# A change to a kernel

A Trainium2 kernel in raw Bass. Each change is traced through the code before it is run; then its result is given, and at the end why.

## The inputs

From the reference program:

~~~python
D_MODEL = 1024
BATCH = 1
SEQ = 512
DEPTH = 1
MEM_LEN = 256
CONV_WIDTH = D_MODEL // 2
CONV_K = 3
ATT_HEADS = 8
HEAD_DIM = 64
ATT_WIDTH = ATT_HEADS * HEAD_DIM
KV_GROUPS = 2
Q_PER_KV = ATT_HEADS // KV_GROUPS
KV_WIDTH = KV_GROUPS * HEAD_DIM
MIX_WIDTH = CONV_WIDTH + ATT_WIDTH
CMP_BLOCK = 32
CMP_STRIDE = 16
CMP_HIDDEN = 256
SLC_BLOCK = 64
N_SELECT = 16
WINDOW = 512
Q_BLOCK = 128
ROPE_THETA = 10000.0
X_HEADS = 4
X_HEAD_DIM = D_MODEL // X_HEADS
D_FF = -(-8 * D_MODEL // (3 * 256)) * 256
EPS = 1e-6
FORCE = 1e4
W_IN_COLS = 3 * CONV_WIDTH + ATT_WIDTH + 6 * KV_WIDTH + 3 * ATT_HEADS
DEPTH_2 = 2
N_HEADS = 16
N_KV_HEADS = 2
GROUP = N_HEADS // N_KV_HEADS
ROT_DIM = HEAD_DIM // 4
ROPE_THETA_2 = 500000.0
WINDOW_2 = 128
BLOCK = 128
CONV_CH = D_MODEL // 2
CONV_WIDTH_2 = 31
D_FF_2 = -(-(8 * D_MODEL) // (3 * 256)) * 256
Q_W = N_HEADS * HEAD_DIM
KV_W = N_KV_HEADS * HEAD_DIM
IN_W = Q_W + 2 * KV_W + 2 * CONV_CH + 2 * D_MODEL
_drawn_inputs = setup_inputs
def setup_inputs(seed=0):
    out = dict(first_inputs(seed))
    for name, value in second_inputs(seed + 1).items():
        if name != "x":
            out[name + "_2"] = value
    return out
def setup_inputs(seed=0):
    import zlib
    import numpy as np
    out = dict(_drawn_inputs(seed))
    spreads = {}
    factors = {'pe_kc': 4.572,
     'norm_mix_2': 8.0,
     'q_norm_2': 8.0,
     'k_norm_2': 8.0,
     'sinks_2': 8.0,
     'conv_b_2': 5.647,
     'conv_ln_g_2': 8.0,
     'conv_ln_b_2': 8.0,
     'norm_ffn_2': 4.779}
    for name, (base, spread) in spreads.items():
        noise = np.random.default_rng([zlib.crc32(name.encode()), seed]).standard_normal(out[name].shape)
        drawn = base * np.exp(spread * noise) if base else spread * noise
        out[name] = __import__('jax').numpy.asarray(drawn.astype(out[name].dtype))
    for name, factor in factors.items():
        out[name] = (out[name] * factor).astype(out[name].dtype)
    return out
~~~

## The kernel

This version passes the check below. Parts that the changes do not touch are left out, as marked.

~~~python
from contextlib import ExitStack
import concourse.bass as bass
from concourse import mybir
import numpy as np
F32 = mybir.dt.float32
F32R = mybir.dt.float32r
BF16 = mybir.dt.bfloat16
I32 = mybir.dt.int32
ALU = mybir.AluOpType
ACT = mybir.ActivationFunctionType
AX = mybir.AxisListType.X
P = 128
T = 512
D = 1024
DT = D // P
# ... lines 16 to 21 left out
LAYERS = 2
# ... lines 23 to 33 left out
UNITS = U_L + LAYERS * V_N
# ... lines 35 to 41 left out
LAYER_COLS = [("norm_mix", 8), ("norm_ffn", 8), ("q_norm", 1), ("k_norm", 1), ("sinks", 16),
# ... lines 43 to 49 left out
PACK_W = LAYER_BASE + LAYERS * LAYER_W + DT
# ... lines 51 to 64 left out
def build(nc, w, x, mem, pos, pack, tables, cmask, w2, wg, rope2, out):
    ctx = ExitStack()
    with ctx:
        def sem(name):
            return ctx.enter_context(nc.semaphore(name))
# ... lines 70 to 86 left out
        neg_sink = place("neg_sink", [P, LAYERS, 16])
# ... lines 88 to 93 left out
        h = place("h", [P, DT, T])
        act_at = [where[0]]
        y_ffn = place("y_ffn", [P, DT, T], F32, act_at)
        x_hi = place("x_hi", [P, DT, T], F32R)
        x_lo = place("x_lo", [P, DT, T], F32R)
# ... lines 99 to 145 left out
        memT = place("memT", [P, DT, MEM], F32, a)
        m_hi = place("m_hi", [P, DT, MEM], F32R, a)
        m_lo = place("m_lo", [P, DT, MEM], F32R, a)
        kx = place("kx", [P, DT, MEM], F32, a)
        vx = place("vx", [P, 2, D], F32, a)
        qx = place("qx", [P, DT, T], F32, a)
        yb = place("yb", [P, DT, T], F32, a)
# ... lines 153 to 168 left out
        sga = place("sga", [P, DT, T], F32, a)
        sgb = place("sgb", [P, DT, T], F32, a)
        o_hi = nc.alloc_sbuf_tensor_at("o_hi", [P, DT, T], F32R, offset=sg_at)
        o_lo = nc.alloc_sbuf_tensor_at("o_lo", [P, DT, T], F32R, offset=sg_at + DT * T * 4)
# ... lines 173 to 183 left out
        bank = ctx.enter_context(nc.psum_tensor("bank", [P, 8, T], F32))
# ... lines 185 to 192 left out
        raw_in = [sem(f"raw_in{s}") for s in range(SLOTS)]
        hi_ready, lo_ready, unit_done = sem("hi_ready"), sem("lo_ready"), sem("unit_done")
        x_in = [sem(f"x_in{k}") for k in range(5)]
        first_in, second_in, ident_in = sem("first_in"), sem("second_in"), sem("ident_in")
        first_gains_in, first_hi, first_lo = sem("first_gains_in"), sem("first_hi"), sem("first_lo")
        gains_in, out_done = sem("gains_in"), sem("out_done")
        const_ready, mask_ready = sem("const_ready"), sem("mask_ready")
        sq_ready, acc_ready, stat_done, std_ready, inv_ready, row_done, r_ready = (sem(n) for n in (
            "sq_ready", "acc_ready", "stat_done", "std_ready", "inv_ready", "row_done", "r_ready"))
        mem_hi, mem_lo = sem("mem_hi"), sem("mem_lo")
        pre_hi, pre_lo, h_ready, t_ready, y_ready = (sem(n) for n in (
            "pre_hi", "pre_lo", "h_ready", "t_ready", "y_ready"))
        NORM_MIX, NORM_MEM, NORM_MIXP, NORM_X, NORM_XP, NORM_F, NORM_FP, NORM_L = range(8)
        half_done = sem("half_done")
# ... lines 207 to 214 left out
        Y_BEFORE, H_BEFORE, H_LAYERS = (0, 8, 18), (0, 8, 24), 40
# ... lines 216 to 238 left out
        def sum_result_squares(pool, n):
            for k in range(1, 6):
                pool.wait_ge(sq_ready, squares_before(n) + k + 1)
                pool.wait_ge(acc_ready if k > 1 else stat_done, n * 7 + k - 1 if k > 1 else nth(n))
                pool.tensor_tensor(acc[:, :], sq[:, 0, :] if k == 1 else acc[:, :], sq[:, k % 2, :],
                                   ALU.add).then_inc(acc_ready, 3 if k == 5 else 1)
        def sum_squares(pool, n, width=T):
            for k in range(1, 8):
# ... lines 247 to 251 left out
                pool.tensor_tensor(acc[:, 0:width], sq[:, 0, 0:width] if k == 1 else acc[:, 0:width], sq[:, k % 2, 0:width],
                                   ALU.add).then_inc(acc_ready, 1)
# ... lines 254 to 312 left out
        def pre_norm_lo(dve, i, k, gain, layer=None):
            dve.wait_ge(pre_hi, pre_before(i) + k + 1)
            dve.scalar_tensor_tensor(out=x_lo[:, k, :], in0=h[:, k, :], scalar=col(gain, k, layer),
                                     in1=x_hi[:, k, :], op0=ALU.mult, op1=ALU.subtract).then_inc(pre_lo, 1)
# ... lines 317 to 369 left out
        def third_unit(pe, u, norm, before=0):
# ... lines 371 to 379 left out
        def linear_halves(pe, us, pre, q, n, norm):
# ... lines 381 to 383 left out
            for half in range(2):
                for k in range(8):
                    pe.wait_ge(pre_lo, pre_before(pre) + 8 * half + k + 1)
# ... lines 387 to 390 left out
                            mm.then_inc(unit_done, 1)
                    if half == 0 and k == 0:
                        half_columns(pe, n, 1)
                    if half == 0 and k == 2:
                        half_rows(pe, n, 1)
            pe.wait_ge(y_ready, Y_BEFORE[q] + 10)
            third_unit(pe, us[2], norm, 4)
        def tokens_major(pe, u, hi, lo, blocks, c0, n, bank_of):
            wh, wl = ki(w_hi, u.slot), ki(w_lo, u.slot)
            for b_ in blocks:
                bk, at = bank_of(b_)
                dst = bank[:, bk, at:at + n]
                for k in range(8):
                    xh, xl = hi[:, k, b_ * P:(b_ + 1) * P], lo[:, k, b_ * P:(b_ + 1) * P]
                    pe.matmul(dst, xh, wh[:, k, c0:c0 + n], start=(k == 0), stop=False)
                    pe.matmul(dst, xl, wh[:, k, c0:c0 + n], start=False, stop=False)
                    mm = pe.matmul(dst, xh, wl[:, k, c0:c0 + n], start=False, stop=(k == 7))
            return mm
        def units(eng, first, count, layer, body):
            turns = count // SLOTS
            if turns >= 2:
                with eng.Fori(0, turns) as i:
                    for s in range(SLOTS):
                        body(Unit(first + s, layer, i), s, i)
            else:
# ... lines 416 to 421 stand in the diff
            return j if i is None else i * SLOTS + j
        def pick(t, j, i):
            return t[:, j, :] if i is None else t[:, bass.ds(i * SLOTS + j, 1), :].rearrange("p o t -> p (o t)")
        def ffn_up_act(act, first, call, layer, ahead=False):
            def body(u, j, i):
                n = tile_of(j, i) + call * FT
                g, up = bank[:, 2 * u.slot, :], bank[:, 2 * u.slot + 1, :]
                if not ahead:
                    split_hi(act, Unit(u.n0 + SLOTS, layer, i))
                act.wait_ge(gu_scaled, n * 2 + 1)
                act.activation(silu[:, :], g, ACT.Silu).then_inc(silu_done, 1)
                act.wait_ge(f_ready, n + 1)
                act.activation(pick(f_hi, j, i), up, ACT.Copy).then_inc(f_hi_done, 1)
                if ahead and j < FT - 1:
                    split_hi(act, Unit(u.n0 + SLOTS + 1, layer, i))
            units(act, first, FT, layer, body)
        def ffn_up_dve(dve, first, norm, call, layer, ahead=False):
            def body(u, j, i):
                n = tile_of(j, i) + call * FT
                g, up = bank[:, 2 * u.slot, :], bank[:, 2 * u.slot + 1, :]
                dve.wait_ge(unit_done, u.n + 1)
                dve.wait_ge(r_ready, nth(norm) + 1)
                dve.tensor_tensor(g, g, rbc[:, :], ALU.mult).then_inc(gu_scaled, 1)
                dve.tensor_tensor(up, up, rbc[:, :], ALU.mult).then_inc(gu_scaled, 1)
                if not ahead:
# ... lines 447 to 453 left out
                    split_lo(dve, Unit(u.n0 + SLOTS + 1, layer, i))
            units(dve, first, FT, layer, body)
        def ffn_pe(pe, first, pre, norm, call, layer):
            us = [Unit(first + s, layer) for s in range(3)]
            if layer is None:
                linear_halves(pe, us, pre, 1, NORM_XP, norm)
            else:
                linear_joined(pe, us, lambda k: pe.wait_ge(pre_lo, pre_before(pre) + k + 1), norm)
            def body(u, j, i):
                pe.wait_ge(f_lo_done, tile_of(j, i) + call * FT + 1)
                linear(pe, u)
            units(pe, first + 3, FT - 3, layer, body)
            down = first + FT
            if layer is None:
                down_halves(pe, down)
                return
            with pe.Fori(0, 2) as i:
                for g in range(2):
                    for part in range(3):
                        u = Unit(down + g * 3 + part, layer)
                        n = i * 6 + u.n
                        if g == 0:
                            pe.wait_ge(f_lo_done, call * FT + (FT if part == 2 else FT - 2))
                        pe.wait_ge(lo_ready, n + 1)
                        ks = range(8 * part, min(8 * part + 8, FT))
# ... lines 479 to 484 stand in the diff
                for part in range(3):
                    u = Unit(down + g * 3 + part)
                    if g == 0:
                        pe.wait_ge(f_lo_done, FT if part == 2 else FT - 2)
                    if (g, part) == (3, 0):
                        pe.wait_ge(y_ready, Y_BEFORE[2] + 4)
                    pe.wait_ge(lo_ready, u.n + 1)
                    ks = range(8 * part, min(8 * part + 8, FT))
                    if g < 3:
                        for m in range(2):
                            for k in ks:
                                mm = products(pe, u, m, k - 8 * part, k, g % 2, k == 0, k == FT - 1, f_hi, f_lo)
                        mm.then_inc(unit_done, 1)
                        continue
                    for half in range(2):
                        for m in range(2):
                            for k in ks:
                                mm = products(pe, u, m, k - 8 * part, k, g, k == 0, k == FT - 1, f_hi, f_lo, HT,
                                              to=2 + 2 * half + m, at=half * HT)
                                if half and part == 2 and (m, k) == (0, 18):
                                    half_columns(pe, NORM_FP, 0)
                            if half and m:
                                mm.then_inc(unit_done, 1)
                            elif part == 2:
                                mm.then_inc(half_done, 1)
                            if half and part == 2 and m == 0:
                                half_rows(pe, NORM_FP, 0)
        block = ctx.enter_context(nc.Block())
        @block.sync
        def _(sp):
            sp.dma_start(w_raw[:, 0, 0:QUARTER], w[0, :, 0:QUARTER]).then_inc(first_in, 16)
            sp.dma_start(w_raw[:, 0, QUARTER:HALF], w[0, :, QUARTER:HALF]).then_inc(second_in, 16)
            sp.dma_start(w_raw[:, 0, HALF:], w[0, :, HALF:]).then_inc(raw_in[0], 16)
            sp.dma_start(gains[:, FIRST_GAINS:], pack[:, FIRST_GAINS:]).then_inc(gains_in, 16)
            sp.dma_start(ident[:, :], tables[:, 0:P]).then_inc(ident_in, 16)
            sp.dma_start(perm[:, :], tables[:, P:2 * P]).then_inc(ident_in, 16)
            sp.dma_start(w_raw[:, 1, :], w[1]).then_inc(raw_in[1], 16)
            sp.wait_ge(first_in, 16)
            sp.dma_start(pos_i[:, :], pos.to_broadcast([P, T])).then_inc(first_in, 16)
            sp.wait_ge(ident_in, 32)
            sp.dma_start(stage[:, 0:6 * P], cmask).then_inc(ident_in, 16)
            sp.dma_start(w_raw[:, 2, :], w[2]).then_inc(raw_in[2], 16)
            sp.dma_start(w2_s[:, :, :, :].rearrange("p a m d -> p (a m d)"), w2).then_inc(ident_in, 16)
            sp.dma_start(wg_s[:, :], wg).then_inc(ident_in, 16)
            with sp.Fori(1, UNITS // SLOTS) as i:
                for s in range(SLOTS):
                    sp.wait_ge(lo_ready, i * SLOTS + (s - 2))
                    sp.dma_start(w_raw[:, s, :], w[bass.ds(i * SLOTS + s, 1)].rearrange("o p c -> (o p) c"))\
                      .then_inc(raw_in[s], 16)
# ... lines 534 to 543 stand in the diff
            "square_r_ready", "fill_half", "fill_out", "hi_half", "lo_half"))
        setup_step, sin_ready = sem("setup_step"), sem("sin_ready")
        GATE_SPLIT, SINKS_NEGATED = 9, 10
        rot_done, rope_cos, rope_sin, rope_done, kx_ready = (sem(n) for n in (
            "rot_done", "rope_cos", "rope_sin", "rope_done", "kx_ready"))
        xf_ready, xc_hi_ready, xc_lo_ready, xf_pe, hid_ready, hid_turned, hc_ready = (sem(n) for n in (
            "xf_ready", "xc_hi_ready", "xc_lo_ready", "xf_pe", "hid_ready", "hid_turned", "hc_ready"))
        kc_step, vc_done, kc_rope, kcm_ready, kcm_dup, vblk_ready = (
            sem(n) for n in ("kc_step", "vc_done", "kc_rope", "kcm_ready", "kcm_dup", "vblk_ready"))
        conv_step, csq_ready, cstat_done, cstd_ready, cinv_ready, crow_done, cn_ready, mix_hi, mix_lo = (sem(n) for n in (
            "conv_step", "csq_ready", "cstat_done", "cstd_ready", "cinv_ready", "crow_done", "cn_ready", "mix_hi", "mix_lo"))
        c_sub, c_sum, c_w = sem("cmp_sub"), sem("cmp_sum"), sem("cmp_weight")
        j_s, j_max, j_neg, j_exp, j_rec, j_w, j_t, j_pta, j_ptd, j_pv, j_o = (sem("job_" + n) for n in (
            "scores", "max", "neg", "exp", "recip", "weight", "turned", "turned_copied_act",
            "turned_copied_dve", "pv", "out"))
        ao_sq, ao_std, ao_inv, ao_n, ao_t = (sem("attn_norm_" + n) for n in ("squares", "std", "inv", "scaled", "turned"))
        JOBS = QB * 8
        root_step, ROOT_STEPS = sem("root_step"), 3
        csq_added = sem("conv_squares_added")
        root_cols = [jcol[:, c:c + QB] for c in (10, 26, 42)]
        def inverse_root(pool):
            x_, y_, t_ = root_cols
            for n in range(ROOT_STEPS):
                pool.wait_ge(root_step, 4 * n + 3)
                pool.tensor_tensor(t_, y_, y_, ALU.mult).then_inc(root_step, 1)
                pool.wait_ge(root_step, 4 * n + 4)
                pool.tensor_tensor(t_, t_, x_, ALU.mult).then_inc(root_step, 1)
                pool.wait_ge(root_step, 4 * n + 5)
                pool.tensor_scalar(t_, t_, -0.5, 1.5, ALU.mult, ALU.add).then_inc(root_step, 1)
# ... lines 573 to 610 left out
        def rope_dve(dve, r):
# ... lines 612 to 617 left out
            dve.tensor_tensor(rope_tile(r), ctmp[:, r % 2, :], rot, ALU.add).then_inc(rope_done, 1)
# ... lines 619 to 642 left out
        def mixer1_pe(pe):
# ... lines 644 to 706 left out
            def compress_unit(kv, part):
                u = Unit((6, 9)[kv] + part)
                pe.wait_ge(lo_ready, u.n + 1)
                for k in range(8):
                    c, dst = 8 * part + k, bank[0:WINDOWS, 2 * kv, 0:2 * P]
# ... lines 712 to 893 left out
        def mixer1_act(act):
# ... lines 895 to 1070 left out
            for k in range(MEM_EARLY, DT):
# ... lines 1072 to 1077 left out
        def mixer1_dve(dve):
            dve.wait_ge(first_hi, 1)
            dve.tensor_tensor(quarter_of(w_lo, 0), quarter_of(w_raw, 0), quarter_of(w_hi, 0), ALU.subtract).then_inc(first_lo, 1)
            pre_norm_lo(dve, 0, 0, "mix_pre")
            dve.wait_ge(hi_half, 1)
            dve.tensor_tensor(quarter_of(w_lo, 1), quarter_of(w_raw, 1), quarter_of(w_hi, 1), ALU.subtract).then_inc(lo_half, 1)
            for k in range(1, DT):
                if k == 3:
                    split_lo_part(dve, Unit(0), 1, 0)
                pre_norm_lo(dve, 0, k, "mix_pre")
# ... lines 1088 to 1096 left out
            dve.tensor_scalar(sinT[:, :], ang, 1 / (2 * np.pi), ROUNDER, ALU.mult, ALU.add).then_inc(setup_step, 1)
            dve.wait_ge(setup_step, 3)
            dve.tensor_scalar(sinT[:, :], sinT[:, :], -ROUNDER, None, ALU.add).then_inc(setup_step, 1)
            for n, c in enumerate((C1, C2, C3)):
                dve.wait_ge(setup_step, 4 + n)
                dve.scalar_tensor_tensor(out=red, in0=sinT[:, :], scalar=-c, in1=ang if n == 0 else red,
                                         op0=ALU.mult, op1=ALU.add).then_inc(setup_step, 1)
# ... lines 1104 to 1126 left out
            for kv in range(2):
                pe_col = gains[:, _cols["pe_v" if kv else "pe_k"][0]:][:, 0:16]
                dve.tensor_tensor(xf[:, kv, :, :], xf[:, kv, :, :], pe_col.unsqueeze(2).to_broadcast([P, 16, WINDOWS]), ALU.add).then_inc(xf_pe, 1)
# ... lines 1130 to 1147 left out
            def conv_op(n):
# ... lines 1149 to 1157 left out
                elif step < 3:
                    ins = dve.scalar_tensor_tensor(out=cv[:, m, step:T], in0=z[:, m, 0:T - step], scalar=wk(2 - step),
                                                   in1=cv[:, m, step:T], op0=ALU.mult, op1=ALU.add)
# ... lines 1161 to 1173 left out
            dve.tensor_tensor(kc2[:, :, :], kc2[:, :, :], rot, ALU.add).then_inc(kc_rope, 1)
# ... lines 1175 to 1184 left out
            def c_softmax(i):
# ... lines 1186 to 1194 left out
                dve.tensor_tensor(e_c[:, i % 2, :].rearrange("p (e m c) -> p e m c", e=2, m=4), s,
                                  v(csm(i, 8)).unsqueeze(3).to_broadcast([P, 2, 4, 32]), ALU.add).then_inc(c_sub, 1)
            def c_weights(i):
                dve.wait_ge(j_exp, i + 1)
                dve.tensor_reduce(csm(i, 16), e_c[:, i % 2, :].rearrange("p (h c) -> p h c", c=32), AX, ALU.add).then_inc(c_sum, 1)
# ... lines 1200 to 1228 left out
            def combine(j):
# ... lines 1230 to 1236 left out
                for e in range(2):
# ... lines 1238 to 1243 left out
                    dve.scalar_tensor_tensor(out=o, in0=bank[:, 6, c0:c0 + HD], scalar=jsm(j, 8, e), in1=o,
                                             op0=ALU.mult, op1=ALU.add).then_inc(j_o, 1)
# ... lines 1246 to 1249 left out
            def root_seed():
                x_, y_, t_ = root_cols
                dve.wait_ge(cstat_done, 1)
                dve.tensor_scalar(x_, bank[:, 7, 0:QB], 1.0 / 512, EPS, ALU.mult, ALU.add).then_inc(root_step, 1)
# ... lines 1254 to 1256 left out
                dve.tensor_scalar(y_.bitcast(I32), t_.bitcast(I32), -1, 0x5f375a00, ALU.mult, ALU.add).then_inc(root_step, 1)
# ... lines 1258 to 1301 left out
            for k in range(MEM_EARLY, DT):
                memory_lo(k)
            inv_columns(dve, NORM_MEM, rcol_mem)
        kx_done, vx_done, qx_done = sem("kx_done"), sem("vx_done"), sem("qx_done")
        x_back, ox_hi, ox_lo = sem("x_back"), sem("ox_hi"), sem("ox_lo")
# ... lines 1307 to 1314 left out
        def cross_pe(pe):
            pe.wait_ge(mem_lo, DT)
# ... lines 1317 to 1327 left out
            def scores(j):
                i, hp = xjob(j)
                if j == 0:
                    pe.wait_ge(qx_done, 4)
                    pe.wait_ge(kx_done, DT)
# ... lines 1333 to 1340 left out
            def turn(j):
                pe.wait_ge(j_exp, X_2 + 2 * (j + 1))
                if j == 0:
                    pe.wait_ge(qx_done, DT)
# ... lines 1345 to 1419 left out
        def halves_act(act, q, n, y, y_gain, src, last, pre, pre_norm, gain, third, fourth=None):
# ... lines 1421 to 1432 left out
            def hi_half_of(half, k):
                act.wait_ge(h_ready, H_BEFORE[q] + 8 * half + k + 1)
# ... lines 1435 to 1455 left out
            for k in range(5, DT):
# ... lines 1457 to 1461 left out
            act.wait_ge(pre_lo, pre_before(pre) + DT + 4)
            for k in range(DT):
# ... lines 1464 to 1478 left out
        def post_norm_step(dve, q, k, y, gain, pre, pre_gain):
            if k < DT:
                dve.wait_ge(y_ready, 8 * q + k + 1)
                dve.tensor_tensor(y[:, k, :], y[:, k, :], rbc[:, :], ALU.mult).then_inc(t_ready, 1)
            if 0 <= k - 1 < DT:
                dve.wait_ge(t_ready, 8 * q + k)
                dve.scalar_tensor_tensor(out=h[:, k - 1, :], in0=y[:, k - 1, :], scalar=col(gain, k - 1), in1=h[:, k - 1, :],
                                         op0=ALU.mult, op1=ALU.add).then_inc(h_ready, 1)
            if k >= 2:
                dve.wait_ge(h_ready, 8 * q + k - 1)
                pre_norm_lo(dve, pre, k - 2, pre_gain)
        def post_norm_halves(dve, q, n, y, pre, pre_gain, third):
# ... lines 1491 to 1494 left out
            for half in range(2):
# ... lines 1496 to 1498 left out
                for i in range(len(parts) + 2):
# ... lines 1500 to 1504 left out
                    if 0 <= i - 1 < len(parts):
                        k, end = parts[i - 1]
                        dve.wait_ge(t_ready, done + end)
                        dve.tensor_tensor(h[:, k:end, cols], h[:, k:end, cols], y[:, k:end, cols], ALU.add).then_inc(h_ready, end - k)
                    for k in range(*(parts[i - 2] if i >= 2 else (0, 0))):
                        dve.wait_ge(h_ready, done + k + 1)
                        dve.wait_ge(pre_hi, pre_before(pre) + 8 * half + k + 1)
# ... lines 1512 to 1517 left out
        def cross_act(act):
# ... lines 1519 to 1522 left out
            for j in range(1, 8):
# ... lines 1524 to 1531 left out
                for k in ((j - 1,) if j < 7 else (6, 7)):
                    act.wait_ge(h_ready, k + 1)
# ... lines 1534 to 1572 left out
            for g in range(4):
                for part in range(3 if g < 3 else 2):
                    u = Unit(U_DN + 3 * g + part)
                    act.wait_ge(unit_done, u.n + 1)
                    if part == 2:
# ... lines 1578 to 1583 left out
            halves_act(act, 2, NORM_FP, y_ffn, "ffn_post", lambda half, m: bank[:, 2 + 2 * half + m, half_cols(half)], Unit(U_DN + 11),
                       3, NORM_L, "norm_mix", Unit(U_L + 2))
        def cross_dve(dve):
# ... lines 1587 to 1657 left out
            post_norm_halves(dve, 2, NORM_FP, y_ffn, 3, "norm_mix", Unit(U_L + 2))
        TABLES_BEFORE, pad_ready = 96, sem("pad_ready")
        l_u, l_ugs, l_sig, l_a, l_tap, l_q, l_vt, l_v_turned, l_v = (sem("l_" + n) for n in (
            "u", "ug_scaled", "sigmoid", "a", "tap", "q", "v_raw", "v_turned", "v"))
        q_sq, q_ss, q_std, q_inv, q_row, q_n, q_rot, q_cos, q_sin, q_rope, l_kx = (sem("l_" + n) for n in (
            "q_sq", "q_ss", "q_std", "q_inv", "q_row", "q_n", "q_rot", "q_cos", "q_sin", "q_rope", "kx"))
        l_gs, l_g = sem("l_gates_scaled"), sem("l_gates")
        q_tabs = sem("l_q_tables")
        ln_sum, ln_mu, ln_c, ln_sq, ln_add, ln_n, ln_y, ln_hi, ln_lo = (sem("ln_" + n) for n in (
            "sum", "mu", "centred", "squares", "squares_added", "normed", "silu", "hi", "lo"))
        co_done, co_ready, mg_sum, mg_hi, mg_lo = (sem("l_" + n) for n in ("co_done", "co_ready", "mg_sum", "mg_hi", "mg_lo"))
        A = {n: sem("a_" + n) for n in ("scores", "max", "exp", "rec", "scaled", "turned", "turned_copied",
                                        "pv", "gated")}
        sink_in = sem("a_sink_in")
        LJ = QB * 8
# ... lines 1673 to 1677 left out
        LAG_T, LAG_V = 3, 4
# ... lines 1679 to 1692 left out
        MERGE_HI_AT, MERGE_LO_AT = 29, 30
        OUT_AT = {32: (0,), 33: (1,), 34: (2,), 35: (3,)}
        STEPS = LJ + LAG_V
# ... lines 1696 to 1711 left out
        def layer_pe(pe, L):
            base = U_L
            norm, pre = L * 2 + NORM_L, L * 2 + 3
# ... lines 1715 to 1740 left out
            if L == 0:
                linear_halves(pe, us, pre, 2, NORM_FP, norm)
            else:
                linear_joined(pe, us, lambda k: pe.wait_ge(pre_lo, pre_before(pre) + k + 1), norm,
                              2, lambda: pe.wait_ge(h_ready, H_LAYERS + L * 16))
# ... lines 1746 to 1766 left out
            def fill_chunks(count):
                for f, k in FILL_TILES[at[0]:at[0] + count]:
                    if k == 0:
# ... lines 1770 to 1783 left out
                        else:
                            pe.wait_ge(co_ready, L * 8 + f - 7)
# ... lines 1786 to 1802 left out
            def scores(j):
# ... lines 1804 to 1809 left out
                if j >= 2:
                    pe.wait_ge(A["max"], (L * LJ + j - 1) * 2)
                c0, k0 = (P, 0) if i == 0 else (0, (i - 1) * P)
                for e in range(2):
                    keys = key_rows(lq[:, 8, :], lkx[:, :], e, g)[:, k0:(i + 1) * P]
                    pe.matmul(bank[:, score_bank(j) + e, c0:2 * P], lq[HD * e:HD * e + HD, tile, i * P:(i + 1) * P], keys,
                              start=True, stop=True).then_inc(A["scores"], 1)
            def turn(j):
                first = 1 if block_of(j) == 0 else 0
                pe.wait_ge(A["scaled"], L * LJ + j + 1)
                if j:
                    pe.wait_ge(A["turned_copied"], L * LJ + j)
# ... lines 1822 to 1824 left out
                mm.then_inc(A["turned"], 1)
            def values(j):
                i, g = block_of(j), j % 8 // 4
                first = 1 if i == 0 else 0
                pe.wait_ge(A["turned_copied"], L * LJ + j + 1)
                if j == 0:
                    pe.wait_ge(q_rope, L * 9 + 9)
                else:
                    pe.wait_ge(A["gated"], L * LJ + j)
# ... lines 1834 to 1837 left out
                mm.then_inc(A["pv"], 1)
# ... lines 1839 to 1846 left out
            for t in range(STEPS):
                if t < LJ:
# ... lines 1849 to 1851 left out
                if 0 <= t - LAG_T < LJ:
# ... lines 1853 to 1858 left out
                if t in OUT_AT:
                    if t == LJ:
                        pe.wait_ge(lo_ready, Unit(base + V_OUT + 1, L).n + 1)
                        pe.wait_ge(co_ready, L * 8 + 8)
                    out_products(((1, 1), (0, 0), (0, 1)), OUT_AT[t])
                if 0 <= t - LAG_V < LJ:
# ... lines 1865 to 1882 left out
        def layer_act(act, L):
            base = U_L
            norm, pre = L * 2 + NORM_L, L * 2 + 3
# ... lines 1886 to 1891 left out
            def gates(n):
                for m in range(2):
                    k, src = 2 * (n - V_GA) + m, bank[:, 2 * Unit(base + n, L).slot + m, :]
                    act.wait_ge(l_gs, L * 16 + k + 1)
                    act.activation((sga if k < 8 else sgb)[:, k % 8, :], src, ACT.Tanh, scale=0.5).then_inc(l_g, 1)
# ... lines 1897 to 1943 left out
            def exps(j):
                c0 = P if block_of(j) == 0 else 0
                act.wait_ge(sink_in, L * LJ + j + 1)
                for e in range(2):
                    act.wait_ge(A["max"], (L * LJ + j) * 2 + e + 1)
                    row = lprob[:, prob_at(j), e, c0:2 * P + 1]
                    act.activation(row, row, ACT.Exp, bias=asm(j, 0, e), scale=-1.0, accum_out=asm(j, 4, e)).then_inc(A["exp"], 1)
            def copy_turned(j):
                act.wait_ge(A["turned"], L * LJ + j + 1)
                if j >= 2:
                    act.wait_ge(A["pv"], L * LJ + j - 1)
                first = 1 if block_of(j) == 0 else 0
                act.activation(lprobT[:, j % 2, :, :].rearrange("p (e c) t -> p e c t", e=2)[:, :, first:, :],
                               bank[:, 4, :].rearrange("p (e c t) -> p e c t", e=2, c=2)[:, :, first:, :], ACT.Copy)\
                   .then_inc(A["turned_copied"], 1)
            def merged_hi(k):
                act.wait_ge(mg_sum, L * 8 + k + 1)
                act.activation(o_hi[:, k, :], sgb[:, k, :], ACT.Copy, scale=0.5).then_inc(mg_hi, 1)
            for t in range(STEPS):
                if 0 <= t - LAG_T < LJ:
                    copy_turned(t - LAG_T)
                if t < LJ:
                    exps(t)
                for f in FILL_END.get(t - 1, ()):
                    if f < 6:
                        act.wait_ge(l_gs, L * 16 + 10 + f + 1)
                        act.activation(sgb[:, 2 + f, :], sgb[:, 2 + f, :], ACT.Tanh, scale=0.5).then_inc(l_g, 1)
# ... lines 1971 to 1977 left out
                    act.wait_ge(cstat_done, L + 2)
                    act.activation(rcol_ln[:, :], bank[:, 7, 0:QB], ACT.Sqrt, bias=eps_c[:, 0:1], scale=1.0 / 512).then_inc(cstd_ready, 1)
                if t == AT_SILU:
                    for m in range(4):
                        act.wait_ge(ln_n, L * 4 + m + 1)
                        act.activation(cy[:, m, :], cy[:, m, :], ACT.Silu, bias=col("ln_b", m, L), scale=col("ln_g", m, L)).then_inc(ln_y, 1)
                if t == AT_HI:
                    for m in range(4):
                        act.wait_ge(ln_y, L * 4 + m + 1)
                        act.activation(c_hi[:, m, :], cy[:, m, :], ACT.Copy).then_inc(ln_hi, 1)
                if MERGE_HI_AT <= t:
                    merged_hi(t - MERGE_HI_AT)
            for k in range(STEPS - MERGE_HI_AT, DT):
                merged_hi(k)
            for j in range(4):
                if j < 3:
                    split_hi(act, Unit(base + V_OUT + j + 3, L))
                for k in (2 * j, 2 * j + 1):
                    act.wait_ge(h_ready, L * 16 + H_LAYERS + k + 1)
                    pre_norm_hi(act, pre + 1, norm + 1, k, "norm_ffn", L)
            split_hi(act, Unit(base + V_OUT + 6, L))
            std_columns(act, norm + 1)
            take_rows(act, norm + 1)
            ffn_up_act(act, base + V_GU, L + 1, L)
            for g in range(4):
# ... lines 2003 to 2009 stand in the diff
            base = U_L
            norm, pre = L * 2 + NORM_L, L * 2 + 3
            if L > 0:
                split_lo(dve, Unit(base + 2, L))
            inv_columns(dve, norm)
            dve.wait_ge(r_ready, nth(norm) + 1)
            done = [0]
            def taps(count):
                for s in range(done[0], done[0] + count):
                    half, tap = divmod(s // 2, TAPS)
                    m = 2 * half + s % 2
                    src, wt = la[:, m, tap:tap + T], col("taps", m * TAPS + tap, L)
                    if tap == 0:
                        dve.wait_ge(l_a, L * 4 + m + 1)
                        dve.wait_ge(pad_ready, L + 1)
                        dve.tensor_scalar(cy[:, m, :], src, wt, col("conv_b", m, L), ALU.mult, ALU.add).then_inc(l_tap, 1)
                    else:
                        dve.wait_ge(l_tap, L * 4 * TAPS + s - 1)
                        dve.scalar_tensor_tensor(out=cy[:, m, :], in0=src, scalar=wt, in1=cy[:, m, :],
                                                 op0=ALU.mult, op1=ALU.add).then_inc(l_tap, 1)
                done[0] += count
            def key_normed():
                dve.wait_ge(q_row, L + 1)
                dve.scalar_tensor_tensor(out=lq[:, 8, :], in0=lq[:, 8, :], scalar=col("k_norm", 0, L),
                                         in1=bank[:, STAT, :], op0=ALU.mult, op1=ALU.mult).then_inc(q_n, 1)
            def roped(p):
                for r in pairs(p):
# ... lines 2037 to 2041 left out
                    dve.tensor_tensor(lq[:, rope_at(r), :], lcos[:, r % 2, 0:T], rot, ALU.add).then_inc(q_rope, 1)
            for n in range(V_FILL):
# ... lines 2044 to 2057 left out
                if n < V_Q and n % 2:
                    for m in range(2):
# ... lines 2060 to 2063 left out
                        dve.scalar_tensor_tensor(out=dst, in0=bank[:, 2 * u.slot + m, :], scalar=1.0, in1=dst,
                                                 op0=ALU.add, op1=ALU.mult).then_inc(l_a, 1)
# ... lines 2066 to 2079 left out
            def softmax(j, o):
                j, o = j if j < LJ else None, o if 0 <= o < LJ else None
                if j is not None:
# ... lines 2083 to 2087 left out
                    if j >= 4:
                        dve.wait_ge(A["turned"], L * LJ + j - 3)
                    for e in range(2):
                        c = 2 * (j % 8) + e
                        dve.wait_ge(A["scores"], (L * LJ + j) * 2 + e + 1)
                        dve.tensor_tensor_reduce(lprob[:, prob_at(j), e, c0:2 * P], bank[:, score_bank(j) + e, c0:2 * P], mask_b[:, c0:2 * P],
                                                 query_factor(j, e), neg_sink[:, L, c:c + 1], ALU.add, ALU.min, asm(j, 0, e)).then_inc(A["max"], 1)
                if o is not None:
                    dve.wait_ge(A["exp"], (L * LJ + o + 1) * 2)
                    dve.reciprocal(asm(o, 12), asm(o, 4)).then_inc(A["rec"], 1)
            def gated(j):
                i, tile = block_of(j), j % 8
                dst = sga[:, tile, i * P:(i + 1) * P]
                dve.wait_ge(A["pv"], L * LJ + j + 1)
                if j == 0:
                    dve.wait_ge(l_g, L * 16 + 8)
                dve.scalar_tensor_tensor(out=dst, in0=dst, scalar=1.0, in1=bank[:, 6, 0:P], op0=ALU.add, op1=ALU.mult).then_inc(A["gated"], 1)
            def conv_gated(k):
                if k % 4 == 3:
                    dve.wait_ge(unit_done, L * V_N + base + V_CO + k // 4 + 1)
                else:
                    dve.wait_ge(co_done, L * 6 + k - k // 4 + 1)
                dve.wait_ge(l_g, L * 16 + (10 if k < 2 else 9 + k))
                dve.scalar_tensor_tensor(out=sgb[:, k, :], in0=sgb[:, k, :], scalar=1.0, in1=bank[:, FILL_BANK[6 + k], :],
                                         op0=ALU.add, op1=ALU.mult).then_inc(co_ready, 1)
            def merged_lo(k):
                dve.wait_ge(mg_hi, L * 8 + k + 1)
                dve.scalar_tensor_tensor(out=o_lo[:, k, :], in0=sgb[:, k, :], scalar=0.5, in1=o_hi[:, k, :],
                                         op0=ALU.mult, op1=ALU.subtract).then_inc(mg_lo, 1)
            taps(FIRST_TAPS)
            for t in range(STEPS):
# ... lines 2119 to 2124 stand in the diff
                    if f < 6:
                        if f % 2:
                            dve.wait_ge(unit_done, L * V_N + base + V_FILL + f // 2 + 1)
                        else:
                            dve.wait_ge(fill_half, L * 3 + 6 + f // 2 + 1)
# ... lines 2130 to 2135 stand in the diff
                if t < len(JOB_TAPS):
                    taps(JOB_TAPS[t])
                if t == AT_MEAN:
                    dve.wait_ge(ln_sum, L + 1)
                    dve.tensor_scalar(acc[:, :], bank[:, 5, :], 1.0 / 512, None, ALU.mult).then_inc(ln_mu, 1)
                for m in CENTRE_AT.get(t, ()):
                    dve.wait_ge(ln_mu, L + 1)
                    dve.tensor_tensor(cy[:, m, :], cy[:, m, :], acc[:, :], ALU.subtract).then_inc(ln_c, 1)
                if t == AT_INV:
                    dve.wait_ge(cstd_ready, L + 1)
                    dve.reciprocal(rcol_ln[:, :], rcol_ln[:, :]).then_inc(cinv_ready, 1)
                for m in NORM_AT.get(t, ()):
                    dve.wait_ge(crow_done, L + 2)
                    dve.wait_ge(ln_c, L * 4 + m + 1)
                    dve.tensor_tensor(cy[:, m, :], cy[:, m, :], bank[:, 5, :], ALU.mult).then_inc(ln_n, 1)
# ... lines 2151 to 2158 stand in the diff
                dve.tensor_tensor(h[:, k, :], h[:, k, :], src, ALU.add).then_inc(h_ready, 1)
            for j in range(4):
                u = Unit(base + V_OUT + j, L)
                dve.wait_ge(unit_done, u.n + 1)
                for m in range(2):
                    residual(2 * j + m, bank[:, 2 * u.slot + m, :])
                if j < 3:
                    split_lo(dve, Unit(u.n0 + 3, L))
                for k in (2 * j, 2 * j + 1):
                    pre_norm_lo(dve, pre + 1, k, "norm_ffn", L)
            split_lo(dve, Unit(base + V_OUT + 6, L))
            inv_columns(dve, norm + 1)
            ffn_up_dve(dve, base + V_GU, norm + 1, L + 1, L)
            for g in range(4):
# ... lines 2173 to 2185 stand in the diff
            cross_pe(pe)
            for L in range(LAYERS):
                layer_pe(pe, L)
        @block.scalar
        def _(act):
            mixer1_act(act)
            cross_act(act)
            for L in range(LAYERS):
                layer_act(act, L)
        @block.vector
        def _(dve):
            mixer1_dve(dve)
            cross_dve(dve)
            dve.tensor_scalar(neg_sink[:, :, :].rearrange("p l c -> p (l c)").rearrange("p (l c) -> p l c", l=LAYERS),
                              gains[:, LAYER_BASE:LAYER_BASE + LAYERS * LAYER_W].rearrange("p (l c) -> p l c", l=LAYERS)[:, :, _cols["sinks"][0] - LAYER_BASE:
                                                                                          _cols["sinks"][0] - LAYER_BASE + 16],
                              -1.0, None, ALU.mult).then_inc(setup_step, 1)
            dve.wait_ge(setup_step, SINKS_NEGATED)
            for L in range(LAYERS):
                layer_dve(dve, L)
        @block.gpsimd
        def _(pool):
            pool.memset(ones[:, :], 1.0).then_inc(const_ready, 1)
            pool.memset(picks[:, 1:].rearrange("p (a b) -> p a b", b=QB + 1)[:, :, 0:QB], 0.0)
            pool.memset(picks[:, 0:QB * QB:QB + 1], 1.0)
            pool.memset(eps_c[:, 0:1], EPS)
# ... lines 2212 to 2221 left out
            for m in range(1, 4):
# ... lines 2223 to 2225 left out
                pool.tensor_tensor(z[:, 0, :], z[:, 0, :], z[:, m, :], ALU.add).then_inc(csq_added, 1)
# ... lines 2227 to 2234 left out
            def sink_column(L, j):
                if j in (2, 3):
                    pool.wait_ge(q_rope, L * 9 + j + 6)
                if j >= 4:
                    pool.wait_ge(A["exp"], (L * LJ + j - 3) * 2)
                sinks = neg_sink[:, L, 2 * (j % 8):2 * (j % 8) + 2]
                pool.tensor_copy(lprob[:, prob_at(j), :, 2 * P], sinks).then_inc(sink_in, 1)
            def scaled(L, j):
                c0 = P if block_of(j) == 0 else 0
                row = lprob[:, prob_at(j), :, c0:2 * P]
                pool.wait_ge(A["exp"], (L * LJ + j + 1) * 2)
                pool.wait_ge(A["rec"], L * LJ + j + 1)
                pool.tensor_tensor(row, row, asm(j, 12).unsqueeze(2).to_broadcast([P, 2, 2 * P - c0]), ALU.mult).then_inc(A["scaled"], 1)
            def merged(L, k):
                pool.wait_ge(A["gated"], L * LJ + 3 * 8 + k + 1)
                pool.wait_ge(co_ready, L * 8 + k + 1)
                pool.tensor_tensor(sgb[:, k, :], sgb[:, k, :], sga[:, k, :], ALU.add).then_inc(mg_sum, 1)
            def sums_of_squares(L, which):
                for n in which:
                    a_, b_ = ((0, 1), (2, 3), (0, 2))[n]
                    pool.wait_ge(ln_sq, L * 4 + max(a_, b_) + 1)
                    if n == 2:
                        pool.wait_ge(ln_add, L * 3 + 2)
                    pool.tensor_tensor(conv_squares(a_), conv_squares(a_), conv_squares(b_), ALU.add).then_inc(ln_add, 1)
            for L in range(LAYERS):
                pool.wait_ge(unit_done, L * V_N + U_L)
                pool.tensor_tensor(la[:, :, 0:PAD], ones_pad, ones_pad, ALU.subtract).then_inc(pad_ready, 1)
                pool.wait_ge(ident_in, TABLES_BEFORE + L * 16 + 16)
                for t in range(9):
                    if t == 0:
                        pool.wait_ge(q_n, L + 1)
                    if t == 1:
                        pool.wait_ge(q_tabs, L * 2 + 1)
                    if t >= 2:
                        pool.wait_ge(q_rope, L * 9 + t - 1)
                    pool.tensor_tensor(lcos[:, t % 2, 0:T], lq[:, rope_at(t), :], cos_q[:, :] if t else cos2, ALU.mult).then_inc(q_cos, 1)
                for j in range(LJ + 1):
                    if j == 0:
                        pool.wait_ge(setup_step, SINKS_NEGATED)
                        pool.wait_ge(q_ss, L * 9 + 9)
                    if j < LJ:
                        sink_column(L, j)
                    if j in (6, 7):
                        sums_of_squares(L, (0,) if j == 6 else (1, 2))
                    if j > 0:
# ... lines 2280 to 2288 stand in the diff
    part = weight[:, cols].reshape(k, P, len(cols)).transpose(1, 0, 2)
    out = []
    for c in range(0, k, rows):
        u = np.zeros((P, rows, UNIT // rows), np.float32)
        m = min(rows, k - c)
        u[:, :m, :len(cols)] = part[:, c:c + m]
        out.append(u.reshape(P, UNIT))
    return out
def spans(weight, lo, hi, rows=8, order=None):
    step = UNIT // rows
    cols = np.arange(lo, hi) if order is None else np.asarray(order)
    return [u for c in range(0, len(cols), step) for u in unit_pack(weight, cols[c:c + step], rows)]
def ffn_units(gate_up, down):
    out = []
    for j in range(FT):
        out += unit_pack(gate_up, np.r_[j * P:(j + 1) * P, FF + j * P:FF + (j + 1) * P])
    return out + spans(down, 0, D)
def tiles(v):
    v = np.asarray(v)
    return v.reshape(-1, P).T
def feature_major(a):
    return np.ascontiguousarray(a.T.reshape(-1, P, a.shape[0]).transpose(1, 0, 2).reshape(P, -1))
def rotation(half, width):
    m = np.zeros((P, P), np.float32)
    for head in range(0, P, HD):
# ... lines 2314 to 2317 left out
def kernel(**inputs):
# ... lines 2319 to 2332 left out
    for l in range(LAYERS):
# ... lines 2334 to 2350 left out
    for l in range(LAYERS):
# ... lines 2352 to 2355 left out
    cols.append(np.zeros((P, DT), np.float32))
# ... lines 2357 to 2381 left out
    out = nc.dram_tensor("out_d", (P, DT * T), F32, kind="ExternalOutput").ap()
    build(nc, out=out.rearrange("p (k t) -> p k t", k=DT), **aps)
    res = run_bass_kernel_spmd(nc, [{n + "_d": a for n, a in arrays.items()}], core_ids=[0])
    y = res.results[0]["out_d"].reshape(P, DT, T).transpose(2, 1, 0).reshape(1, T, D)
    return np.ascontiguousarray(y)
~~~

## The check

Each version is built for the chip and then run in the instruction-level simulator with its race detector on. The run must end, and the outputs must be finite and agree with the reference within bounds. A version can fail by a data race, a semaphore race, a deadlock, NaN or inf, wrong values, a read of memory that it has not written, or a refusal by the build. The simulator fills memory that was never written with NaN and refuses most reads of bytes that still belong to an earlier tile.

## Change 1, to the kernel above

~~~diff
--- before.py
+++ after.py
@@ -416,6 +416,7 @@
                 turns = 0
             for j in range(turns * SLOTS, count):
                 body(Unit(first + j, layer), j, None)
+        down_first = sem("down_first")
         gu_scaled, silu_done, f_ready, f_hi_done, f_lo_done = (sem(n) for n in (
             "gate_up_scaled", "silu_done", "f_ready", "f_hi_done", "f_lo_done"))
         def tile_of(j, i):
@@ -479,6 +480,8 @@
                         for m in range(2):
                             for k in ks:
                                 mm = products(pe, u, m, k - 8 * part, k, g, k == 0, k == FT - 1, f_hi, f_lo)
+                            if part == 2 and m == 0:
+                                mm.then_inc(down_first, 1)
                         mm.then_inc(unit_done, 1)
         def down_halves(pe, down):
             for g in range(4):
@@ -534,10 +537,10 @@
             for s in range(2):
                 sp.wait_ge(lo_ready, UNITS - SLOTS + 1 + s)
                 sp.dma_start(w_raw[:, s, :], w[UNITS + s]).then_inc(raw_in[s], 16)
-            for k in range(0, DT, 2):
-                sp.wait_ge(h_ready, H_LAYERS + 16 * LAYERS - DT + k + 2)
-                sp.dma_start(out[:, k:k + 2, :], h[:, k:k + 2, :]).then_inc(out_done, 16)
-            sp.wait_ge(out_done, 16 * (DT // 2))
+            for k in range(DT):
+                sp.wait_ge(h_ready, H_LAYERS + 16 * LAYERS - DT + k + 1)
+                sp.dma_start(out[:, k, :], h[:, k, :]).then_inc(out_done, 16)
+            sp.wait_ge(out_done, 16 * DT)
         q_ready, kv_ready, vtok_ready, gate_step, gate_ready = (sem(n) for n in (
             "q_ready", "kv_ready", "vtok_ready", "gate_step", "gate_ready"))
         square_r_ready, fill_half, fill_out, hi_half, lo_half = (sem(n) for n in (
@@ -2003,7 +2006,7 @@
                 for part in range(3):
                     if g < 3 or part < 2:
                         split_hi(act, Unit(base + V_DN + 3 * g + part + 3, L))
-                for k in (2 * g, 2 * g + 1):
+                for k in (2 * g, 2 * g + 1) if L + 1 < LAYERS else ():
                     act.wait_ge(h_ready, L * 16 + H_LAYERS + 8 + k + 1)
                     pre_norm_hi(act, pre + 2, norm + 2, k, "norm_mix", L + 1)
         def layer_dve(dve, L):
@@ -2119,6 +2122,11 @@
                 softmax(t, t - 1)
                 if 0 <= t - LAG_V < LJ:
                     gated(t - LAG_V)
+                if t == STEPS - 1:
+                    dve.wait_ge(A["gated"], L * LJ + LJ)
+                    dve.wait_ge(mg_sum, L * 8 + 7)
+                    dve.wait_ge(co_ready, L * 8 + 8)
+                    dve.tensor_tensor(sgb[:, 7, :], sgb[:, 7, :], sga[:, 7, :], ALU.add).then_inc(mg_sum, 1)
                 if t == 2:
                     roped(4)
                 for f in FILL_END.get(t, ()):
@@ -2130,6 +2138,8 @@
                         dve.tensor_tensor(sgb[:, 2 + f, :], bank[:, FILL_BANK[f], :], rbc[:, :], ALU.mult).then_inc(l_gs, 1)
                     else:
                         conv_gated(f - 6)
+                if MERGE_LO_AT <= t:
+                    merged_lo(t - MERGE_LO_AT)
                 if t - 1 in L_SPLIT_AT:
                     n, p = L_SPLIT_AT[t - 1]
                     split_lo_part(dve, Unit(base + n, L), p, L * 6 + 6 + n - 16)
@@ -2151,8 +2161,6 @@
                 for m in LO_AT.get(t, ()):
                     dve.wait_ge(ln_hi, L * 4 + m + 1)
                     dve.tensor_tensor(c_lo[:, m, :], cy[:, m, :], c_hi[:, m, :], ALU.subtract).then_inc(ln_lo, 1)
-                if MERGE_LO_AT <= t:
-                    merged_lo(t - MERGE_LO_AT)
             for k in range(STEPS - MERGE_LO_AT, DT):
                 merged_lo(k)
             def residual(k, src):
@@ -2173,13 +2181,15 @@
                 for part in range(3):
                     u = Unit(base + V_DN + 3 * g + part, L)
                     if part == 2:
+                        dve.wait_ge(down_first, L * 4 + g + 1)
+                        residual(2 * g, bank[:, 2 * (g % 2), :])
                         dve.wait_ge(unit_done, u.n + 1)
-                        for m in range(2):
-                            residual(2 * g + m, bank[:, 2 * (g % 2) + m, :])
+                        residual(2 * g + 1, bank[:, 2 * (g % 2) + 1, :])
                     if g < 3 or part < 2:
                         split_lo(dve, Unit(u.n0 + 3, L))
-                for k in (2 * g, 2 * g + 1):
-                    pre_norm_lo(dve, pre + 2, k, "norm_mix", L + 1)
+                if L + 1 < LAYERS:
+                    for k in (2 * g, 2 * g + 1):
+                        pre_norm_lo(dve, pre + 2, k, "norm_mix", L + 1)
         @block.tensor
         def _(pe):
             mixer1_pe(pe)
@@ -2280,9 +2290,9 @@
                         scaled(L, j - 1)
                     if j > 28:
                         merged(L, j - 29)
-                for k in range(LJ - 28, DT):
+                for k in range(LJ - 28, DT - 1):
                     merged(L, k)
-                for n in (1, 2):
+                for n in (1, 2) if L + 1 < LAYERS else (1,):
                     sum_squares(pool, L * 2 + NORM_L + n)
 def unit_pack(weight, cols, rows=8):
     k = weight.shape[0] // P
~~~

### Trace

**Step 1. Hunks in order.**
- `down_first = sem("down_first")`: one new semaphore.
- `ffn_pe`, layered path: `mm.then_inc(down_first, 1)` at `part == 2 and m == 0`.
- SP: four two-tile output DMAs become eight one-tile DMAs; touches `h_ready`, `out_done`, `h`, `out`.
- `layer_act`: the closing `pre_norm_hi` runs only if `L + 1 < LAYERS`.
- `layer_dve`, `t == STEPS - 1`: new DVE add into `sgb[:, 7, :]`, incrementing `mg_sum`.
- `merged_lo` moves earlier within its `t` (two hunks).
- `layer_dve` down-projection: `residual(2 * g, ...)` waits `down_first`, and `residual(2 * g + 1, ...)` waits `unit_done`; the closing `pre_norm_lo` becomes conditional.
- Pool: `merged` stops at k = 6; the last layer sums squares only for n = 1.

**Step 2. Count of `down_first`.** `ffn_pe` returns through `down_halves` when `layer is None`, so only layers increment. `pe.Fori(0, 2)` times two g gives 4 per layer. DVE waits `L * 4 + g + 1`: L=0 gives 1..4, and L=1 gives 5..8. Counts agree, and PE alone increments.

**Step 3. Is bank `2 * (g % 2)` final at that increment?** D_FF = 11·256 = 2816, so FT = 22 and part 2 has k = 16..21. Loop m is outside k, so m=0 ends with k=21, where `k == FT - 1` sets stop. `mm` there is what `products` returns, the same kind of value that carries `unit_done` after m=1. The body of `products` is left out. The Trainium skill's TensorE page states that matmuls complete in program order, so the earlier partial products into that bank have landed too.

**Step 4. Does DVE now collide with PE in PSUM?** While DVE reads bank 0 (g=0), PE writes m=1, which DVE later reads at `2 * (g % 2) + 1`, bank 1. The PSUM page of the Trainium skill puts collisions within one bank and quadrant, and these are different banks. PE's next group, g=1, uses banks 2 and 3.

Could PE return to bank 0 at g=2 before DVE has read it? PE waits `lo_ready` for relative unit 6, which DVE splits at g=1, part 0 (`u.n0 + 3`). That follows both g=0 residuals in DVE's stream. The m=0 residual only moves earlier, and the second keeps its place before that split. For g=3, PE waits on unit 9, split at g=2, part 0, after g=1's residuals. The reuse is covered.

**Step 5. Output DMA.** H_LAYERS = 40, LAYERS = 2, DT = 8. The wait is 64 + k + 1: 65 for k=0, 69 for k=4, 72 for k=7. In layer 1 the residuals start from 56: eight after attention reach 64, then FFN tile k raises it to 65 + k. Order 2g, 2g+1 is kept, so tile k is the one that satisfies its wait. The operands `out[:, k, :]` and `h[:, k, :]` are both [128, 512]. No later write of `h` exists. Eight DMAs share `out_done`, but the only wait is 16·8 = 128, the full total, so partial counts cannot satisfy it.

**Step 6. Removed final pre-norm.** For L=1 the removals cover `pre_norm_hi`, `pre_norm_lo` and `sum_squares` with n=2. All three use `L + 1 < LAYERS`, so L=0 keeps all and L=1 drops all. Would anyone wait for them? Consumers of that norm are next-layer lines: `inv_columns(dve, norm)` and `linear_joined(pe, us, ... pre_lo ...)` at a layer's start, with norm + 2 being the next layer's number. No layer 2 exists. PE's 1865 to 1882 are left out, so a statistics wait there cannot be excluded from print. SP waits only on `h_ready`.

**Step 7. The new DVE add: can its waits be met?** LJ = 32 and STEPS = 36, so t = 35. `gated(31)` precedes it, bringing `gated` to L·32 + 32; this wait also orders the read of `sga[:, 7, :]` after its write. `mg_sum >= L*8 + 7` needs Pool k=0..6: j = 29..32 give 0..3, and `range(4, 7)` gives 4, 5, 6. Pool k=6 needs `gated` 31, incremented at DVE t=34, and `scaled(31)` needs `rec` 32 from `softmax(32, 31)` at t=32. None of these is behind the new wait.

Is `co_ready >= L*8 + 8` possibly behind it, since `FILL_END` comes later in t? PE at t = 32 waits the same `co_ready` value before its `values(28)`, and DVE `gated(28)` at t=32 waits that PV. So `conv_gated(7)` must already sit at DVE t ≤ 31. No cycle there.

**Step 8. Is `mg_sum` now a race between two incrementers?** DVE waits 7 before adding the eighth, so all Pool increments of the layer precede it. Layer 1's first Pool increment waits `gated` 57. DVE reaches that after layer 0's `merged_lo(7)`, which waits `mg_hi` 8, which waits `mg_sum` 8. The count is monotone with one possible source per value.

**Step 9. Bytes of tile 7.** `o_hi` and `o_lo` are placed at `sg_at` and `sg_at + DT*T*4`. The line setting `sg_at` is left out; if it is the start of `sga`, `o_hi[:, 7, :]` overlaps `sga[:, 7, :]`. ACT's `merged_hi(7)` waits `mg_sum` 8, after the add's reads completed. `merged_lo(7)` waits `mg_hi`, so it also sees the new `sgb`. The add's operands all lie in SBUF and start at partition 0, so the quadrant hazard on the VectorE page of the Trainium skill does not arise.

**Step 10. The moved `merged_lo`.** At t=30 it handles k=0, at t=33 k=3, at t=35 k=5; 6 and 7 follow the loop. k=0 needs ACT's `merged_hi(0)` at t=29, and Pool's merge at j=29 needing `rec` 29 (DVE t=29) and `gated` 25 (t=28). Does ACT at t-1 need any DVE work that now follows `merged_lo` in t? Printed ACT work uses `FILL_END.get(t - 1)` of its own t, thus older DVE turns. DVE's `split_lo_part` trails by one turn (`L_SPLIT_AT[t - 1]`). ACT would need it through reuse of a weight slot three units later. Lines 1971 to 1977 and the tables are left out; the printed lines show no cycle. Moving it before `LO_AT` is harmless: the conv products needing `c_lo` for tile 0 finish before `merged_lo(0)`.

**Step 11. Pool after the shortened merge.** It goes to `sum_squares`, gated by `sq_ready`. For n=1 those squares follow ACT's reads of `h`, after DVE's residuals and hence after the new add. So `acc` reuse stays ordered without `merged(7)`.

**Step 12. Weighing.** Nothing printed yields a race, a wrong count or a cycle. The riskiest new access is the DVE read of bank `2 * (g % 2)` while PE still works on the other half; `dve.wait_ge(down_first, L * 4 + g + 1)` closes it. The remaining doubt lies in the hidden schedule tables around the moved `merged_lo`, where a deadlock would be the likeliest failure. The forecast is a pass.

Verdict before the run: it passes the check (chance of passing: 86 in 100).

### Result

The version passed the check. It also gave the right result on a Trainium2 chip.

## Why change 1 passed

A near version failed with a data race:

~~~text
RaceCondition: Single-core race (core 0)
READ(sgb_129) without proper synchronization with prior op WRITE(sgb_129) which is Pool instruction #170, but this READ is only synchronized with Pool instructions through #169.
Prior Instruction I-15386 :  PL TensorTensor wait:S[l_co_ready]>=8 out=[dt.float32@sgb_129_set+3584:[[4096, 128], [1, 512]]] in=[dt.float32@sgb_129_set+3584:[[4096, 128], [1, 512]], dt.float32@sga_128_set+3584:[[4096, 128], [1, 512]]] op=AluOpType.add  update:S[l_mg_sum]++1
[cut]
~~~

From that version to this one:

~~~diff
--- before.py
+++ after.py
@@ -2291,5 +2291,5 @@
                     if j > 28:
                         merged(L, j - 29)
-                for k in range(LJ - 28, DT):
+                for k in range(LJ - 28, DT - 1):
                     merged(L, k)
                 for n in (1, 2) if L + 1 < LAYERS else (1,):
~~~

The easiest place to break is tile 7 of `sgb`, whose merge moves from Pool to DVE. The line that keeps it right is `for k in range(LJ - 28, DT - 1):`, which is `range(4, 7)`. Pool now makes seven merges per layer, k = 0..6, and DVE makes the eighth after `dve.wait_ge(mg_sum, L * 8 + 7)`.

The near version kept `range(LJ - 28, DT)`, so Pool also ran `merged(L, 7)`. The message names that write: a Pool add at offset 3584 = 7·512 with `l_co_ready` >= 8, which is k = 7 in layer 0. The READ is likely DVE's new add. Its wait for 7 covers Pool through the seventh merge, likely the "#169" of the message, and not write #170. Both engines would also increment `mg_sum` for the same tile, and `sga` would be added twice; the wrong values are not run.

The rule comes from the message: a read must be synchronised with the earlier write of the same bytes. In the passing version no Pool merge touches tile 7. DVE's own inputs are ordered by `dve.wait_ge(A["gated"], L * LJ + LJ)` and `dve.wait_ge(co_ready, L * 8 + 8)`. ACT reads the sum through `act.wait_ge(mg_sum, L * 8 + k + 1)`, which is 8 for layer 0.

The trace in hindsight. The forecast was right. Step 8 decided it: with `mg_sum` at 7, all of Pool's merges of the layer precede DVE's eighth. Step 7 supplied the seven merges, and the near version shows what an eighth Pool merge does.

Step 6 is false in "SP waits only on `h_ready`": printed SP lines also wait on `lo_ready`, `ident_in`, `first_in` and `out_done`. The conclusion stands, since none of these comes from the removed pre-norm.

Steps 6, 9 and 10 leaned on left-out lines: PE's tail, `sg_at` and the schedule tables. Step 10's remark that ACT needs the split through slot reuse was a guess. The result settles the doubt about a deadlock from the moved `merged_lo`, and about a hidden wait on the removed norm.

To carry over. When the last item of one engine's loop moves to another engine, check that the first engine's loop bound drops by that item and that the new wait counts exactly the increments left to the first engine.
